# A change to a kernel

A Trainium2 kernel in raw Bass. Each change is traced through the code before it is run; then its result is given, and at the end why.

## The inputs

From the reference program:

~~~python
D_MODEL = 2048
BATCH = 1
SEQ = 256
DEPTH = 1
N_META = 16
GDN_HEADS = 16
GDN_DK = 128
GDN_DV = 128
CONV_K = 4
CHUNK = 64
FOX_HEADS = 16
FOX_DH = 128
Q_BLOCK = 128
D_FF = 4 * D_MODEL
NORM_EPS = 1e-6
GDN_QK = GDN_HEADS * GDN_DK
GDN_V = GDN_HEADS * GDN_DV
GDN_CONV_DIM = 2 * GDN_QK + GDN_V
FOX_W = FOX_HEADS * FOX_DH
IN_SPLITS = (GDN_CONV_DIM, GDN_V, GDN_HEADS, GDN_HEADS, 3 * FOX_W, FOX_HEADS, D_MODEL, D_MODEL)
N_IN = sum(IN_SPLITS)
IN_SPLIT_IDX = tuple(int(i) for i in np.cumsum(IN_SPLITS)[:-1])
DEPTH_2 = 2
N_MIXERS = 2
ROPE_THETA = 500000.0
BLOCK = 128
POS_OFFSET_MAX = 1024
NEG_INF = -1e30
MLA_HEADS = 16
MLA_Q_RANK = 512
MLA_KV_RANK = 512
MLA_NOPE = 128
MLA_ROPE = 64
MLA_V = 128
MLA_WIDTH = MLA_HEADS * MLA_V
MLA_IN = MLA_Q_RANK + MLA_KV_RANK + MLA_ROPE + MLA_WIDTH
SWA_Q_HEADS = 32
SWA_KV_HEADS = 4
SWA_GROUP = SWA_Q_HEADS // SWA_KV_HEADS
SWA_HEAD_DIM = 64
SWA_WINDOW = 128
SWA_ROPE_DIM = SWA_HEAD_DIM // 4
N_MLA = (DEPTH_2 + 1) // 2
def setup_inputs(seed=0):
    out = dict(first_inputs(seed))
    for name, value in second_inputs(seed + 1).items():
        if name != "x":
            out[name + "_2"] = value
    return out
def setup_inputs(seed=0):
    import zlib
    import numpy as np
    out = dict(_drawn_inputs(seed))
    spreads = {}
    factors = {'mix_norm_g': 4.494,
     'gdn_norm_g': 7.938,
     'fox_q_norm_g': 8.0,
     'fox_k_norm_g': 8.0,
     'mlp_norm_g': 3.083,
     'mla_q_norm_2': 8.0,
     'mla_kv_norm_2': 4.531,
     'swa_sinks_2': 4.992}
    for name, (base, spread) in spreads.items():
        noise = np.random.default_rng([zlib.crc32(name.encode()), seed]).standard_normal(out[name].shape)
        drawn = base * np.exp(spread * noise) if base else spread * noise
        out[name] = __import__('jax').numpy.asarray(drawn.astype(out[name].dtype))
    for name, factor in factors.items():
        out[name] = (out[name] * factor).astype(out[name].dtype)
    return out
~~~

## The kernel

This version passes the check below. Parts that the changes do not touch are left out, as marked.

~~~python
from contextlib import ExitStack
import numpy as np
import concourse.bass as bass
from concourse import mybir
P = 128
D = 2048
KT = D // P
META, SEQ = 16, 256
TOK = META + SEQ
HEADS = 16
FF = 4 * D
EPS = 1e-6
# ... lines 13 to 27 left out
LEVELS = (1, 2, 4, 8, 16, 32, 64)
# ... lines 29 to 38 left out
FOLD = META + P
# ... lines 40 to 76 left out
    at, parts, n = {}, [], 0
# ... lines 78 to 81 left out
        at[name] = (n, n + a.shape[1])
# ... lines 83 to 132 left out
CONST, CONST_AT = constants()
EARLY = CONST_AT["future"][0]
X_PARTS = 4
BLOCK = 2 * SEQ + 24
# ... lines 137 to 143 left out
def program(nc, stream, consts_in, vecs_in, xT_in, positions_in, rows, meta_rows, out):
    with ExitStack() as ctx:
        cursor = [-(-nc.sbuf_base // 64) * 64]
        def place(name, shape, dt=F32, at=None):
            size = int(np.prod(shape[1:])) * 4
            where = cursor[0] if at is None else at
            if at is None:
                cursor[0] += -(-size // 64) * 64
            return nc.alloc_sbuf_tensor_at(name, list(shape), dt, offset=where)
        def region(size):
            start = cursor[0]
            cursor[0] += size
            return start
        raw = place("raw", [P, RING, SLAB])
        w_hi = place("w_hi", [P, RING, SLAB], F32R)
        w_lo = place("w_lo", [P, RING, SLAB], F32R)
        u_at = region(KT * 2 * TOK * 4)
        u = place("u", [P, KT, 2, TOK], F32R, u_at)
        h_gained = place("h_gained", [P, KT, SEQ], F32, u_at)
        ya_at = region(KT * BLOCK * 4)
        def joined(name, where):
            both = place(name, [P, KT, BLOCK], F32R, where)[:, :, 0:2 * SEQ]
            return both.rearrange("p k (a n) -> p k a n", a=2)
# ... lines 167 to 169 left out
        yb_x = place("yb", [P, KT, 2, SEQ], F32R, yb_at)
        h = place("h", [P, KT, SEQ], F32, yb_at)
        mx_at = region(2 * KT * SEQ * 4)
        mx_x = place("mx", [P, KT, 2, SEQ], F32R, mx_at)
        xT = place("xT", [P, KT, TOK], F32, mx_at)
        consts_at = cursor[0]
        consts = place("consts", [P, CONST.shape[1]])
        vecs = place("vecs", [P, VEC_N])
        tokcol = place("tokcol", [P, 3, 4, 32])
        gains = place("gains", [P, 2, KT])
        top = cursor[0]
        def const(name, lo=0, hi=None, rows_=P):
            a, b = CONST_AT[name]
            return consts[0:rows_, a + lo:(b if hi is None else a + hi)]
        def vec(name, k=0, n=1):
            a = VEC_AT[name][0] + k
# ... lines 186 to 197 stand in the diff
        end_span = (top, nc.sbuf_usable_end // 64 * 64)
        bank = [ctx.enter_context(nc.psum_tensor(f"bank{b}", [P, 512], F32)) for b in range(8)]
        proj = bank[0:2]
        named = {}
        def sem(name):
            if name not in named:
                named[name] = ctx.enter_context(nc.semaphore(name.replace(" ", "_")))
            return named[name]
# ... lines 206 to 220 left out
        def split_lo(dve, phase, n, i=None, per=0):
            m, slot, _ = slab_no(phase, n, i, per)
            dve.wait_ge(hi_ready, m + 1)
            dve.tensor_tensor(w_lo[:, slot], raw[:, slot], w_hi[:, slot].bitcast(F32),
                              ALU.subtract).then_inc(lo_ready, 1)
# ... lines 226 to 245 left out
        def products(pe, phase, slab, o, x, first, last, i=None, per=0, ready=None, midway=None):
# ... lines 247 to 256 left out
        def full_tile(pe, phase, n, x, width, slab, i=None, slabs_per=0, tiles_per=0, ready=None, midway=None):
# ... lines 258 to 289 left out
        def norm_act(act):
            for k in range(KT):
# ... lines 292 to 294 left out
                act.activation(norm_sq[:, k % 4], xT[:, k], ACT.Square).then_inc(sem("norm sq"), 1)
# ... lines 296 to 298 left out
            act.activation(norm_ln[:], bank[2][:, :TOK], ACT.Ln, scale=1.0 / D,
                           bias=const("eps")).then_inc(sem("norm root"), 1)
            act.wait_ge(sem("norm root"), 1)
            act.activation(norm_rs[:], norm_ln[:], ACT.Exp, scale=-0.5).then_inc(sem("norm root"), 1)
# ... lines 303 to 327 left out
        def norm_dve(dve):
            for k in range(2, KT):
                dve.wait_ge(sem("norm sq"), k + 1)
# ... lines 331 to 339 left out
            for k in range(KT + 1):
# ... lines 341 to 345 left out
                if k:
                    dve.wait_ge(sem("norm hi"), k)
                    dve.tensor_tensor(u[:, k - 1, 1], norm_v[:, (k - 1) % 4], u[:, k - 1, 0].bitcast(F32),
                                      ALU.subtract).then_inc(sem("norm lo"), 1)
# ... lines 350 to 361 left out
        def high_part(act, norm, k):
            await_tile(act, NORM_AFTER[norm], k)
            act.activation(ux[:, k, 0], h[:, k], ACT.Copy, scale=gain(norm, k)).then_inc(sem("u hi"), 1)
        def low_part(dve, norm, k):
            dve.wait_ge(sem("u hi"), norm * KT + k + 1)
            dve.scalar_tensor_tensor(out=ux[:, k, 1], in0=h[:, k], scalar=gain(norm, k),
                                     in1=ux[:, k, 0].bitcast(F32), op0=ALU.mult,
                                     op1=ALU.subtract).then_inc(sem("u lo"), 1)
# ... lines 370 to 380 left out
                    gp.wait_ge(sem("sum"), n - 1)
# ... lines 382 to 386 left out
                    gp.wait_ge(sem("sum"), n)
                gp.tensor_tensor(late_sum[:, 0], late_sum[:, 0], late_sq[:, k % 2], ALU.add).then_inc(sem("sum"), 1)
                if norm == 1:
                    gp.wait_ge(sem("sum"), n + 1)
# ... lines 391 to 397 left out
        def total(pe, norm):
            if norm == 3:
                pe.wait_ge(sem("sum"), (norm + 1) * KT - 1)
                pe.matmul(bank[2][:, 0:SEQ], const("ones"), late_sum[:, 0], start=True, stop=False)
                pe.wait_ge(sem("norm sq"), KT + 1)
# ... lines 403 to 405 left out
            pe.wait_ge(sem("sum"), (norm + 1) * KT)
            pe.matmul(bank[2][:, 0:SEQ], const("ones"), late_sum[:, 0], start=True,
                      stop=True).then_inc(sem("total"), 1)
            if norm == 1:
                pe.wait_ge(sem("sum of gained"), KT)
                pe.matmul(bank[2][:, SEQ:2 * SEQ], const("ones"), late_sum[:, 1], start=True,
                          stop=True).then_inc(sem("total of gained"), 1)
        def root_of_total(act, norm):
# ... lines 414 to 416 left out
            act.activation(late_ln[:], bank[2][:, 0:SEQ], ACT.Ln, scale=1.0 / D,
                           bias=const("eps")).then_inc(sem("total ln"), 1)
            act.wait_ge(sem("total ln"), norm + 1 + (norm > 1))
            act.activation(late_rs[:], late_ln[:], ACT.Exp, scale=-0.5).then_inc(sem("rs"), 1)
        mt = Temps("mix", [mx_span, end_span])
        conv_in = [mt(f"conv_in_{x}", [P, 3 + TOK]) for x in "kvq"]
        kT, vT, qT = (mt(x, [P, TOK]) for x in ("kT", "vT", "qT"))
        gate_th = mt("th", [P, TOK])
        z_raw, z_silu = mt("z_raw", [P, SEQ]), mt("z_silu", [P, SEQ])
        fq, fk, fv = mt("fq", [P, SEQ]), mt("fk", [P, TOK]), mt("fv", [P, TOK])
        sq, rs_t = mt("sq", [P, TOK]), mt("rs", [P, TOK])
        ln_t = sq
        q_dec = mt("q_dec", [P, SEQ])
        row = mt("row", [P, 3, TOK])
        g_exp, decay, decay_b = mt("g_exp", [P, TOK]), mt("decay", [P, TOK]), mt("decay_b", [P, FOLD])
        g_diff, qk = mt("g_diff", [P, TOK + P]), mt("qk", [P, TOK])
        b_mat, prod = mt("b_mat", [P, FOLD]), mt("prod", [P, FOLD])
        inv, part, both = mt("inv", [P, 2, FOLD]), mt("part", [P, 2, FOLD]), mt("both", [P, 2, P])
        decay_t = part[:, 1, META:]
        k_dec, k_dec_m = mt("k_dec", [P, P]), mt("k_dec_m", [P, P])
        v_beta = mt("v_beta", [P, 2, P])
        coef_m, solve_m = mt("coef_m", [P, META, META]), mt("solve_m", [P, META])
        state, rhs, v_new = mt("state", [P, P]), mt("rhs", [P, P]), mt("v_new", [P, P])
        v_new_m = mt("v_new_m", [P, P])
        y_out = mt("y_out", [P, SEQ])
        f_bias, f_p = mt("f_bias", [P, META + P + TOK]), mt("f_p", [P, META + P + TOK])
        f_pt, f_pt_m = f_bias[:, 0:3 * P], mt("f_pt_m", [P, SEQ])
        f_v, f_v_m = mt("f_v", [P, 2, P]), mt("f_v_m", [P, P])
        col = mt("col", [P, 3, 4])
        half_beta, neg_beta_eg, to_last, neg_g, eg_col = (mt(x, [P, 3]) for x in
                                                          ("half_beta", "neg_beta_eg", "to_last", "neg_g", "eg_col"))
        eg_last = mt("eg_last", [P, 2])
        f_max, f_sum, f_inv = mt("f_max", [P, 2]), mt("f_sum", [P, 2]), mt("f_inv", [P, 2])
        FW = (META + P, TOK)
# ... lines 451 to 461 stand in the diff
            (140, "meta v"), (142, "meta state"), (142, "step", 6), (144, "k state", 0), (148, "v new", 0),
            (152, "state", 0), (167, "k state", 1), (169, "v new", 1), (171, "state", 1), (179, "o sum"))
        ACT_PLAN = (
            (29, "columns"), (56, "tanh", "v"), (64, "tanh", "q"), (65, "tanh", "k"), (65, "last tanh", "z"),
            (66, "k square"), (72, "k root"), (79, "cols"), (81, "decay"), (83, "turned"), (90, "fq square"),
            (96, "fq root"), (99, "fk square"), (105, "fk root"), (116, "soft"), (120, "f v"), (126, "q square"),
            (127, "f pt"), (127, "f out"), (141, "v new m"), (142, "state"), (149, "v new", 0), (160, "tanh", "z"), (169, "v new", 1),
# ... lines 469 to 475 stand in the diff
            (127, "inverse turned", 4), (127, "mask", 5), (127, "meta", 1), (127, "f out"), (128, "level", 5), (128, "meta", 2), (129, "inverse turned", 5), (129, "final"),
            (135, "mask", 6), (137, "level", 6), (142, "rhs", 0), (157, "state"), (160, "silu", "z"), (168, "rhs", 1), (174, "o add"),
            (182, "y"), (184, "y lo"))
        HEAD = MIX_TILES * KT
        def z_tanh(n):
            return z_silu[:] if n < HEADS else f_p[:, 0:SEQ]
        def window(plan, head, size=HEAD, count=HEADS):
            steps = [(at % size, head + 1 - at // size, step) for at, *step in plan]
            return sorted((step for step in steps if 1 <= step[1] <= count), key=lambda step: step[0])
        def windows(size, count, *plans):
            return count + max(at // size for plan in plans for at, *_ in plan)
# ... lines 487 to 496 left out
        early_sig = [[z_raw, gate_th], [conv_in[2], vT], [fk, fv]]
# ... lines 498 to 501 left out
        at = Temps("att", [mx_span, (yb_at + KT * SEQ * 4, yb_at + 2 * KT * SEQ * 4), end_span])
# ... lines 503 to 583 left out
        def _(gp):
# ... lines 585 to 604 left out
            def k_meta(n):
# ... lines 606 to 609 left out
                gp.wait_ge(sem("unit k"), n)
                gp.tensor_copy(metas[:, 0:META], kT[:, 0:META]).then_inc(sem("meta copied"), 1)
            def fox_metas(n):
                b, turn = head_tile("fv", n)
                gp.wait_ge(tile_free[b], turn + 2)
                at_ = META_AT["fv"]
                gp.tensor_copy(metas[:, at_:at_ + META], fv[:, 0:META]).then_inc(sem("meta copied"), 1)
                gp.wait_ge(sem("row inv"), n)
                for t in range(2):
                    at_ = META_AT[f"fox{t}"]
# ... lines 620 to 641 left out
            for n in range(4):
                shift = n % 2
                if n % 2 == 0:
                    step(gp.tensor_scalar(angle[:], pos_f[:], const("freq_" + ("mla", "swa")[n // 2]), None,
# ... lines 646 to 649 left out
                step(gp.tensor_scalar(turns[:], turns[:], ROUND, None, ALU.subtract))
# ... lines 651 to 661 left out
        def _(pe):
            ident = const("identity", META, META + P)
# ... lines 664 to 667 left out
            def pe_columns(n):
                if n > 1:
                    return
                pe.wait_ge(sem("scalars"), 2)
                for c, (t0, w) in enumerate(CHUNKS):
                    mm = pe.transpose(bank[3][0:w, c * P:(c + 1) * P], sc_out[:, t0:t0 + w], ident)
                mm.then_inc(sem("scalar columns"), 1)
            def ones_sum(name, n, width):
                at_ = norm_of_head(name, n)
# ... lines 677 to 684 stand in the diff
                if n > 1:
                    pe.wait_ge(sem("prod"), 6 * (n - 1))
                for t0, w in MAIN:
                    pe.matmul(bank[5][0:w, t0:t0 + w], kT[:, t0:t0 + w], kT[:, t0:t0 + w], start=True, stop=True)
                pe.matmul(bank[5][:, 0:META], kT[:, 0:P], kT[:, 0:META], start=True,
                          stop=True).then_inc(sem("kk"), 1)
            def pe_turn(n):
                pe.wait_ge(sem("unit k"), n)
# ... lines 693 to 695 left out
                pe.transpose(bank[3][0:w, 0:P], kT[:, t0:t0 + w], ident).then_inc(sem("k turned"), 1)
                pe.wait_ge(sem("silu"), 4 * n - 3)
                if n > 1:
                    pe.wait_ge(sem("v new"), 2 * (n - 1))
# ... lines 700 to 702 left out
            def pe_qk(n):
                pe.wait_ge(sem("unit k"), n)
                pe.wait_ge(sem("silu"), 4 * n - 2)
                if n > 1:
                    pe.wait_ge(sem("gdn y"), 2 * (n - 1))
                for t0, w in MAIN:
                    mm = pe.matmul(bank[6][0:w, t0:t0 + w], kT[:, t0:t0 + w], qT[:, t0:t0 + w], start=True,
                                   stop=True)
                mm.then_inc(sem("qk"), 1)
# ... lines 712 to 721 left out
            def pe_step(n, lv):
                pe.wait_ge(sem("prod"), (n - 1) * 6 + lv)
                pe.wait_ge(sem("part"), 12 * (n - 1) + 2 * lv)
                if lv == 1:
                    pe.wait_ge(sem("qk decayed"), n)
# ... lines 727 to 737 left out
            def pe_meta_v(n):
# ... lines 739 to 741 left out
                pe.transpose(bank[3][0:META, 0:P], solve_m[:, :], ident).then_inc(sem("v new m sum"), 1)
            def pe_meta_state(n):
                pe.wait_ge(sem("k dec"), 2 * n)
                pe.wait_ge(sem("v new m"), n)
                pe.matmul(bank[3][:, P:2 * P], k_dec_m[:, :], v_new_m[:, :], start=True,
                          stop=True).then_inc(sem("state sum"), 1)
            def pe_k_state(n, c):
# ... lines 749 to 755 left out
                pe.wait_ge(sem("qk decayed"), n)
# ... lines 757 to 759 left out
            def pe_v_new(n, c):
# ... lines 761 to 763 left out
                pe.matmul(bank[4][:, P:2 * P], both[:, c], rhs[:, :], start=True,
                          stop=True).then_inc(sem("v new sum"), 1)
            def pe_state(n, c):
                t0, w = MAIN[c]
                pe.wait_ge(sem("v new"), 2 * n - 1 + c)
# ... lines 769 to 771 left out
                pe.matmul(bank[6][:, c * P:(c + 1) * P], v_new[:, :], qk[:, t0:t0 + w], start=False,
                          stop=True).then_inc(sem("gdn o"), 1)
            def pe_logits(n):
                pe.wait_ge(sem("unit fk"), n)
# ... lines 776 to 966 left out
            def mla_rotate(n):
                pe.wait_ge(sem("rotated"), n)
                pe.wait_ge(sem("mla qr"), n)
                pe.matmul(bank[6][:, :SEQ], const("turn_mla"), q_rope[:], start=True, stop=True).then_inc(
# ... lines 971 to 1012 left out
            for t in range(SWA_KV_TILES):
                full_tile(pe, "swa_kv", t, ux_seq, 2 * SEQ, 2 * t, ready=("u lo", 3 * KT, 1),
                          midway=None if t else lambda: total(pe, 2))
                if 1 <= t <= 2:
                    await_tile(pe, "swa_kv", t - 1)
                    pe.wait_ge(sem("rotated"), SWA_K_TURNS - 1 + 4 * (t - 1))
                    pe.matmul(bank[6][:, :SEQ], const("turn_swa"), k_two[:, t - 1], start=True, stop=True).then_inc(
# ... lines 1020 to 1045 left out
            def swa_rotate(n):
                await_tile(pe, "swa", 2 * n - 2)
                pe.wait_ge(sem("rotated"), SWA_Q_ROTATED + n - 1)
                pe.matmul(bank[6][:, :SEQ], const("turn_swa"), q_s[:, n % 2], start=True, stop=True).then_inc(
# ... lines 1050 to 1090 left out
        def _(act):
# ... lines 1092 to 1096 left out
            act.activation(sc_t[1][:], sc_t[0][:], ACT.Exp, scale=-1.0).then_inc(sem("sc act"), 1)
            act.activation(sc_rate[:], vec("a_log"), ACT.Exp).then_inc(sem("sc act"), 1)
            act.wait_ge(sem("sc act"), 2)
            act.activation(sc_t[2][:], sc_t[1][:], ACT.Ln, bias=1.0).then_inc(sem("sc act"), 1)
            act.activation(sc_t[3][:], sc_x[:], ACT.Tanh, scale=0.5).then_inc(sem("sc act"), 1)
            def act_columns(n):
                if n > 1:
                    return
                act.wait_ge(sem("scalar columns"), 1)
# ... lines 1106 to 1109 left out
            def square(name, n, src, width, pre):
                act.activation(sq[:, :width], src, ACT.Square, scale=pre).then_inc(sem("length sq"), 1)
            def root(name, n, width, scale, last_unit, eps="eps"):
                at_ = norm_of_head(name, n)
                act.wait_ge(sem("length sum"), at_)
                if name == "gdn k" and n > 1:
                    act.wait_ge(sem("length rs"), at_ - 1)
                act.activation(ln_t[:, :width], bank[2][:, :width], ACT.Ln, scale=scale,
                               bias=const(eps)).then_inc(sem("length ln"), 1)
                if last_unit[1]:
                    act.wait_ge(sem(last_unit[0]), last_unit[1])
                act.wait_ge(sem("length ln"), at_)
                act.activation(rs_t[:, :width], ln_t[:, :width], ACT.Exp, scale=-0.5).then_inc(
                    sem("length rs"), 1)
            def act_tanh(n, x):
# ... lines 1125 to 1130 left out
                if n * 4 - 4 + c:
                    act.wait_ge(sem("silu"), n * 4 - 4 + c)
                if x == "z":
                    if n == HEADS:
                        act.wait_ge(sem("fox p turned"), n - 1)
                    elif n > 1:
                        act.wait_ge(sem("gdn y"), 2 * (n - 1))
                    act.activation(z_tanh(n), z_raw[:], ACT.Tanh, scale=0.5).then_inc(sem("silu tanh"), 1)
                else:
                    y = {"v": vT, "q": qT, "k": kT}[x]
                    first = META if x == "q" else 0
                    act.activation(gate_th[:, first:], y[:, first:], ACT.Tanh, scale=0.5).then_inc(sem("silu tanh"), 1)
                if x == ("k" if n < HEADS else "z"):
                    act.preload_act_table_set("natural_log_exp_and_others")
# ... lines 1145 to 1152 stand in the diff
                act.activation(fq[:], qT[:, META:], ACT.Square, scale=P * EPS ** 0.5).then_inc(sem("q squared"), 1)
            def act_fq_square(n):
                b, turn = head_tile("fq", n)
                act.wait_ge(tile_free[b], turn + 2)
                act.wait_ge(sem("length rs"), norm_of_head("gdn k", n))
                square("fox q", n, fq[:], SEQ, 1.0)
            def act_fk_square(n):
                b, turn = head_tile("fk", n)
                act.wait_ge(tile_free[b], turn + 2)
                act.wait_ge(sem("length rs"), norm_of_head("fox q", n))
                square("fox k", n, fk[:], TOK, 1.0)
# ... lines 1164 to 1170 stand in the diff
                if n > 1:
                    act.wait_ge(sem("neg beta eg"), n - 1)
                    act.wait_ge(sem("state"), 2 * (n - 1))
                act.activation(half_beta[:], col[:, :, 0], ACT.Copy, scale=0.5).then_inc(sem("cols"), 1)
                act.activation(neg_g[:], col[:, :, 1], ACT.Copy, scale=-1.0).then_inc(sem("cols"), 1)
                act.activation(eg_col[:], col[:, :, 1], ACT.Exp).then_inc(sem("cols"), 1)
                for c, (t0, w) in enumerate(CHUNKS[:2]):
                    act.activation(to_last[:, c:c + 1], col[:, c, 1:2], ACT.Exp, scale=-1.0,
                                   bias=row[:, 1, t0 + w - 1:t0 + w]).then_inc(sem("cols"), 1)
# ... lines 1180 to 1184 left out
            def act_decay(n):
                act.wait_ge(sem("cols"), 6 * n)
                act.wait_ge(sem("g diff"), 2 * n)
                if n > 1:
                    act.wait_ge(sem("qk decayed"), n - 1)
                    act.wait_ge(sem("decay beta"), n - 1)
                    act.wait_ge(sem("b mat"), 4 * (n - 1))
                    act.wait_ge(sem("step"), 6 * (n - 1))
                for c, (t0, w) in enumerate(CHUNKS):
                    act.activation(decay[:, t0:t0 + w], g_diff[:, t0:t0 + w], ACT.Exp,
                                   bias=neg_g[:, c:c + 1]).then_inc(sem("decay"), 1)
                act.activation(decay_t, g_diff[:, TOK:], ACT.Exp, bias=col[:, 2, 1:2]).then_inc(sem("decay"), 1)
            def act_turned(n):
# ... lines 1198 to 1201 left out
                act.activation(k_dec[:, :], bank[3][:, 0:P], ACT.Copy, scale=to_last[:, 1:2]).then_inc(sem("k dec"), 1)
# ... lines 1203 to 1205 left out
                for c in range(2):
                    act.activation(v_beta[:, c], bank[4][:, c * P:(c + 1) * P], ACT.Copy,
                                   scale=half_beta[:, c + 1:c + 2]).then_inc(sem("v beta"), 1)
            def act_v_new_m(n):
                act.wait_ge(sem("v new m sum"), n)
                act.activation(v_new_m[0:META, :], bank[3][0:META, 0:P], ACT.Copy).then_inc(sem("v new m"), 1)
# ... lines 1212 to 1214 left out
            def act_v_new(n, c):
                act.wait_ge(sem("v new sum"), 2 * n - 1 + c)
                act.activation(v_new[:], bank[4][:, P:2 * P], ACT.Copy).then_inc(sem("v new"), 1)
            def act_y_hi(n):
                act.wait_ge(sem("gdn y"), 2 * n)
# ... lines 1220 to 1227 left out
            def act_soft(n):
# ... lines 1229 to 1231 left out
                if n == HEADS:
                    act.wait_ge(sem("silu"), 4 * n)
# ... lines 1234 to 1237 left out
            def act_f_pt(n):
# ... lines 1239 to 1252 left out
                act.activation(k_dec_m[0:META, :], turned["k"], ACT.Copy,
                               scale=to_last[0:META, 0:1]).then_inc(sem("k dec"), 1)
# ... lines 1255 to 1288 left out
            def gate_tanh(t):
# ... lines 1290 to 1292 left out
                act.activation(x, x, ACT.Tanh, scale=0.5).then_inc(sem("silu tanh"), 1)
# ... lines 1294 to 1310 left out
            def mix_high(i):
                k = slice(i, i + 1)
                act.wait_ge(sem("mix v"), i + 1)
                act.activation(mx_x[:, k, 0, :], mix_v[:, None, :], ACT.Copy, scale=0.5).then_inc(sem("mix hi"), 1)
# ... lines 1315 to 1329 left out
            def matrix_split(phase, norm, turns=(), begun=False):
# ... lines 1331 to 1343 left out
                else:
                    await_tile(act, phase, KT - 1)
                    act.activation(both_rs[:], h[:, KT - 1], ACT.Square).then_inc(sem("norm sq"), 1)
# ... lines 1347 to 1380 left out
            def c_root(g):
                act.wait_ge(sem("c sum"), (g + 1) * RT)
                act.activation(norm_ln[:, :SEQ], bank[2][:, :SEQ], ACT.Ln, scale=1.0 / MLA_RANK,
                               bias=const("eps")).then_inc(sem("c root"), 1)
# ... lines 1385 to 1393 left out
            for t in range(MLA_IN_TILES):
                ahead("mla_in", 2 * t + 2)
                if t == 0:
                    root_of_total(act, 1)
                    act.wait_ge(sem("gained"), 2)
                    act.activation(late_ln[:], late_sq[:, 0], ACT.Ln, scale=1.0 / D,
                                   bias=const("eps")).then_inc(sem("total ln"), 1)
# ... lines 1401 to 1489 left out
            def swa_exp(n, s):
                exps(HEADS + 2 * n - 1 + s, s)
                act.activation(exp_sink[s][:], row_max[s][:], ACT.Exp,
                               bias=vec("sinks", 2 * n - 2 + s)).then_inc(sem("head e"), 1)
# ... lines 1494 to 1515 left out
        def _(dve):
# ... lines 1517 to 1527 left out
            dve.tensor_scalar(sc_x[:], proj[b][:, 0:TOK], vec("bias"), None, ALU.add).then_inc(tile_free[b], 1)
# ... lines 1529 to 1558 left out
            def dve_conv(n, x):
# ... lines 1560 to 1562 left out
                if n > 1:
# ... lines 1564 to 1566 left out
                    elif x == "q":
                        dve.wait_ge(sem("qk"), n - 1)
                        dve.wait_ge(sem("q squared"), n - 1)
# ... lines 1570 to 1581 left out
            def dve_silu(n, x):
                c = "vqkz".index(x)
                dve.wait_ge(sem("silu tanh"), n * 4 - 3 + c)
                if x == "z":
                    if n > 1:
                        dve.wait_ge(sem("gdn y"), 2 * n - 2)
                    dve.scalar_tensor_tensor(out=z_silu[:], in0=z_tanh(n), scalar=1.0, in1=z_raw[:],
                                             op0=ALU.add, op1=ALU.mult).then_inc(sem("silu"), 1)
# ... lines 1590 to 1592 left out
                dve.scalar_tensor_tensor(out=y[:, first:], in0=gate_th[:, first:], scalar=1.0, in1=y[:, first:], op0=ALU.add,
                                         op1=ALU.mult).then_inc(sem("silu"), 1)
            def dve_g_diff(n):
                if n > 1:
                    dve.wait_ge(sem("cols"), 6 * (n - 1))
                    dve.wait_ge(sem("prod sum"), 7 * (n - 1))
                    dve.wait_ge(sem("decay"), 4 * (n - 1))
# ... lines 1600 to 1605 left out
                dve.tensor_tensor(g_diff[:, 0:TOK], row[:, 1], const("future"), ALU.add).then_inc(sem("g diff"), 1)
                dve.tensor_tensor(g_diff[:, TOK:], const("past"), row[:, 1, FOLD:], ALU.subtract).then_inc(
                    sem("g diff"), 1)
            def unit(name, n, y, width, scalar, done):
                dve.wait_ge(sem("length rs"), norm_of_head(name, n))
                dve.scalar_tensor_tensor(out=y[:, :width], in0=y[:, :width], scalar=scalar,
                                         in1=rs_t[:, :width], op0=ALU.mult, op1=ALU.mult).then_inc(sem(done), 1)
            def dve_fox_bias(n):
# ... lines 1614 to 1617 left out
                for t in range(2):
                    dve.scalar_tensor_tensor(out=f_bias[:, F_AT[t]:F_AT[t] + FW[t]], in0=row[:, 2, 0:FW[t]],
                                             scalar=col[:, t + 1, 2:3], in1=const(f"fox{t}"), op0=ALU.subtract,
                                             op1=ALU.subtract, reverse1=True).then_inc(sem("fox bias"), 1)
            def dve_decay_b(n):
                dve.wait_ge(sem("decay"), 4 * n)
# ... lines 1624 to 1626 left out
                dve.tensor_tensor(decay_b[:], decay[:, 0:FOLD], row[:, 0, 0:FOLD], ALU.mult).then_inc(
                    sem("decay beta"), 1)
            def dve_b_mat(n):
                dve.wait_ge(sem("decay beta"), n)
                dve.wait_ge(sem("decay"), 4 * n)
                dve.wait_ge(sem("col"), n)
                dve.wait_ge(sem("kk"), n)
# ... lines 1634 to 1647 left out
                dve.tensor_tensor(inv[:, 0, META:], const("identity", META), prod[:, META:], ALU.add).then_inc(
# ... lines 1649 to 1652 left out
            def dve_q_dec(n):
# ... lines 1654 to 1656 left out
                dve.wait_ge(sem("silu"), 4 * n - 2)
                dve.wait_ge(sem("g exp"), n)
                if n > 1:
                    dve.wait_ge(sem("gdn o"), 2 * (n - 1))
                dve.tensor_tensor(q_dec[:], qT[:, META:], g_exp[:, META:], ALU.mult).then_inc(sem("q dec"), 1)
            def dve_qk(n):
                dve.wait_ge(sem("qk"), n)
                dve.wait_ge(sem("decay"), 4 * n)
                if n > 1:
                    dve.wait_ge(sem("gdn o"), 2 * (n - 1))
                dve.tensor_tensor(qk[:, META:], bank[6][:, META:TOK], decay[:, META:],
                                  ALU.mult).then_inc(sem("qk decayed"), 1)
# ... lines 1669 to 1672 left out
            def dve_level(n, lv):
                last = lv + 1 == len(LEVELS)
# ... lines 1675 to 1700 left out
            def dve_meta(n, part_):
                if part_ == 0:
                    dve.wait_ge(sem("silu"), 4 * n - 3)
                    if n > 1:
                        dve.wait_ge(sem("v new m sum"), n - 1)
                    dve.scalar_tensor_tensor(out=solve_m[:], in0=vT[:, 0:META], scalar=0.5, in1=row[:, 0, 0:META],
                                             op0=ALU.mult, op1=ALU.mult).then_inc(sem("meta step"), 1)
                    dve.wait_ge(sem("fox bias"), 2 * n)
                    dve.wait_ge(sem("decay beta"), n)
# ... lines 1710 to 1714 left out
                for j in (range(2), range(2, 9), range(9, META - 1))[part_]:
                    dve.wait_ge(sem("meta step"), META * (n - 1) + 1 + j)
                    dve.scalar_tensor_tensor(out=solve_m[:, j + 1:], in0=coef_m[:, j, j + 1:],
                                             scalar=solve_m[:, j:j + 1], in1=solve_m[:, j + 1:], op0=ALU.mult,
                                             op1=ALU.subtract, reverse1=True).then_inc(sem("meta step"), 1)
            def dve_final(n):
                dve.wait_ge(sem("inverse"), 11 * n - 4)
                dve.wait_ge(sem("step t"), 6 * n - 1)
                if n > 1:
                    dve.wait_ge(sem("v new sum"), 2 * (n - 1))
                dve.tensor_tensor(both[:, 0], bank[7][:, META:FOLD], const("upper"), ALU.mult).then_inc(
                    sem("inverse"), 1)
                dve.tensor_tensor(both[:, 1], inv[:, 1, META:], const("upper"), ALU.mult).then_inc(
                    sem("inverse"), 1)
            def dve_rhs(n, c):
# ... lines 1730 to 1732 left out
                if 2 * n - 2 + c:
                    dve.wait_ge(sem("v new sum"), 2 * n - 2 + c)
                dve.scalar_tensor_tensor(out=rhs[:], in0=bank[4][:, 0:P], scalar=neg_beta_eg[:, c + 1:c + 2],
                                         in1=v_beta[:, c], op0=ALU.mult, op1=ALU.add).then_inc(sem("rhs"), 1)
            def dve_state(n):
                dve.wait_ge(sem("state sum"), 2 * n)
                dve.wait_ge(sem("state"), 2 * n - 1)
# ... lines 1740 to 1747 stand in the diff
                dve.wait_ge(sem("length rs"), norm_of_head("gdn o", n))
                if n > 1:
                    dve.wait_ge(sem("ya lo"), n - 1)
                    dve.wait_ge(sem("ya hi"), n - 1)
                dve.scalar_tensor_tensor(out=y_out[:], in0=bank[6][:, 0:SEQ], scalar=vec("gdn_norm"),
                                         in1=rs_t[:, :SEQ], op0=ALU.mult, op1=ALU.mult).then_inc(
                                             sem("gdn y"), 1)
                dve.wait_ge(sem("gdn y"), 2 * n - 1)
                dve.wait_ge(sem("silu"), n * 4)
                dve.scalar_tensor_tensor(out=y_out[:], in0=y_out[:], scalar=0.5, in1=z_silu[:], op0=ALU.mult,
                                         op1=ALU.mult).then_inc(sem("gdn y"), 1)
            def dve_y_lo(n):
                dve.wait_ge(sem("ya hi"), n)
                dve.tensor_tensor(ya_x[:, bass.ts(n - 1, 1), 1, :], y_out[:, None, :],
                                  ya_x[:, bass.ts(n - 1, 1), 0, :].bitcast(F32), ALU.subtract).then_inc(
                                      sem("ya lo"), 1)
            def dve_logits(n):
                dve.wait_ge(sem("fox s"), n)
                dve.wait_ge(sem("fox bias"), 2 * n)
# ... lines 1767 to 1780 left out
            def dve_f_out(n):
                dve.wait_ge(sem("yb hi"), n)
                dve.tensor_tensor(yb_x[:, bass.ts(n - 1, 1), 1, :], bank[3][:, None, 0:SEQ],
                                  yb_x[:, bass.ts(n - 1, 1), 0, :].bitcast(F32), ALU.subtract).then_inc(
                                      sem("yb lo"), 1)
# ... lines 1786 to 1792 stand in the diff
                         "logits": dve_logits, "soft": dve_soft, "f out": dve_f_out, "rhs": dve_rhs,
                         "state": dve_state, "y": dve_y, "y lo": dve_y_lo}
            def mix_stream(head, upto, done):
                for k in range(done, upto):
                    if k % HALF_KT == 0 and k < HEAD and (head or k >= KT):
                        split_lo(dve, "mix", head * MB + k // HALF_KT + 2)
                    if k in (z_out, fq_out):
                        x = "z" if k == z_out else "fq"
                        await_slab(dve, "mix", head * MB + 2 * ORDER[x] + 1)
                        if head:
                            dve.wait_ge(sem("silu" if x == "z" else "fox s"), (4 if x == "z" else 1) * head)
                            if x == "fq":
                                dve.wait_ge(sem("length sq"), norm_of_head("gdn o", head))
                        b, _ = tile_no("mix", head * MIX_TILES + ORDER[x])
                        sum_halves((z_raw if x == "z" else fq)[:], b).then_inc(tile_free[b], 1)
            def sum_halves(o, b):
                return dve.tensor_reduce(o, proj[b][:].rearrange("p (a n) -> p n a", a=2), AX.X, ALU.add)
            z_out, fq_out = ((ORDER[x] + 1) * KT + 1 for x in ("z", "fq"))
            def gate_out(t):
                await_slab(dve, "merge", 2 * t + 1)
                b, _ = tile_no("merge", t)
                if t < EARLY_GATES:
# ... lines 1815 to 1845 left out
            def mix_low(i):
                k = slice(i, i + 1)
                dve.wait_ge(sem("mix hi"), i + 1)
                dve.scalar_tensor_tensor(out=mx_x[:, k, 1, :], in0=mix_v[:, None, :], scalar=0.5,
                                         in1=mx_x[:, k, 0, :].bitcast(F32), op0=ALU.mult,
                                         op1=ALU.subtract).then_inc(sem("mix lo"), 1)
            for t in range(EARLY_GATES, len(MERGE)):
# ... lines 1853 to 1865 left out
                dve.wait_ge(sem("silu tanh"), 4 * HEADS + 2 * i + side + 1)
                dve.scalar_tensor_tensor(out=x[:], in0=gate_tile(("gate a", "gate b")[side], i), scalar=1.0, in1=x[:],
                                         op0=ALU.add, op1=ALU.mult).then_inc(sem("silu"), 1)
                if side:
                    dve.wait_ge(sem("silu"), 4 * HEADS + 2 * i + 2)
# ... lines 1871 to 1912 left out
            def up_tile(q, s, i=None):
# ... lines 1914 to 1926 left out
                dve.tensor_tensor(ya_x[:, t, 1, :], sum_t[:, s, None, :], ya_x[:, t, 0, :].bitcast(F32),
                                  ALU.subtract).then_inc(sem("hidden lo"), 1)
# ... lines 1929 to 1945 left out
            def c_low(g):
                for k in range(RT):
                    dve.wait_ge(sem("c hi"), g * RT + k + 1)
                    dve.tensor_tensor(c_x[:, g * RT + k, 1], c_raw[:, g * RT + k],
                                      c_x[:, g * RT + k, 0].bitcast(F32), ALU.subtract).then_inc(sem("c lo"), 1)
# ... lines 1951 to 2137 left out
def lay_out(i):
# ... lines 2139 to 2205 left out
    bias, a_log = np.zeros((P, 1), f32), np.zeros((P, 1), f32)
# ... lines 2207 to 2232 left out
~~~

## The check

Each version is built for the chip and then run in the instruction-level simulator with its race detector on. The run must end, and the outputs must be finite and agree with the reference within bounds. A version can fail by a data race, a semaphore race, a deadlock, NaN or inf, wrong values, a read of memory that it has not written, or a refusal by the build. The simulator fills memory that was never written with NaN and refuses most reads of bytes that still belong to an earlier tile.

## Change 1, to the kernel above

~~~diff
--- before.py
+++ after.py
@@ -186,12 +186,13 @@
             return vecs[:, a:a + n]
         class Temps:
             def __init__(self, tag, spans):
-                self.tag, self.spans = tag, [list(s) for s in spans]
+                self.tag, self.spans, self.at = tag, [list(s) for s in spans], {}
             def __call__(self, name, shape, dt=F32):
                 size = -(-int(np.prod(shape[1:])) * 4 // 64) * 64
                 for s in self.spans:
                     if s[0] + size <= s[1]:
                         s[0] += size
+                        self.at[name] = s[0] - size
                         return nc.alloc_sbuf_tensor_at(f"{self.tag}_{name}", list(shape), dt, offset=s[0] - size)
                 raise AssertionError((self.tag, name))
         mx_span = (mx_at, mx_at + 2 * KT * SEQ * 4)
@@ -451,11 +452,14 @@
         F_AT = (0, META + P)
         META_AT = {"k": 0, "fv": 32, "fox0": 64, "fox1": 96}
         metas = mt("metas", [P, P])
+        ones_r = place("ones_r", [P, P], F32R, consts_at + 4 * CONST_AT["ones"][0])
+        k_sq_hi = place("k_sq_hi", [P, TOK], F32R, mt.at["qk"])
+        k_sq_lo = place("k_sq_lo", [P, TOK], F32R, mt.at["th"])
         MB = 2 * MIX_TILES
         def norm_of_head(name, n):
             return n * 4 - 3 + ("gdn k", "fox q", "fox k", "gdn o").index(name)
         PE_PLAN = (
-            (28, "columns"), (73, "k sum"), (80, "turn"), (82, "qk"), (83, "kk"), (96, "fq sum"), (97, "transpose"),
+            (28, "columns"), (74, "k sum"), (80, "turn"), (82, "qk"), (83, "kk"), (96, "fq sum"), (97, "transpose"),
             (101, "prod", 1), (104, "fk sum"), (107, "step", 1), (110, "turn inverse", 1), (110, "prod", 2), (112, "step", 2),
             (115, "turn inverse", 2), (115, "prod", 3), (116, "logits"), (116, "turn v"), (117, "step", 3), (124, "turn inverse", 3), (124, "prod", 4), (124, "turn p"),
             (125, "step", 4), (128, "turn inverse", 4), (128, "prod", 5), (128, "fox out"), (131, "step", 5), (135, "turn inverse", 5), (135, "prod", 6),
@@ -469,7 +473,7 @@
             (176, "o square"), (180, "o root"), (185, "y hi"))
         DVE_PLAN = (
             (36, "conv", "v"), (49, "conv", "q"), (51, "silu", "v"), (60, "conv", "k"), (62, "silu", "q"),
-            (63, "silu", "k"), (71, "unit k"), (72, "g diff"), (72, "fox bias"), (76, "last silu", "z"), (84, "decay b"),
+            (63, "silu", "k"), (66, "k rest"), (71, "unit k"), (72, "g diff"), (72, "fox bias"), (76, "last silu", "z"), (84, "decay b"),
             (86, "b mat"), (92, "qk"), (96, "level", 0), (98, "mask", 1), (99, "q dec"), (103, "unit fq"),
             (105, "unit fk"), (108, "level", 1), (112, "inverse turned", 1), (112, "mask", 2), (112, "level", 2), (114, "inverse turned", 2), (114, "mask", 3),
             (114, "logits"), (119, "level", 3), (120, "soft"), (120, "inverse turned", 3), (120, "mask", 4), (127, "level", 4), (127, "meta", 0),
@@ -677,8 +681,12 @@
                 pe.wait_ge(sem("length sq"), at_)
                 if at_ > 1:
                     pe.wait_ge(sem("length ln"), at_ - 1)
-                squares = gate_th if name == "gdn k" else sq
-                pe.matmul(bank[2][:, :width], const("ones"), squares[:, :width], start=True,
+                if name == "gdn k":
+                    pe.matmul(bank[2][:, :width], ones_r[:], k_sq_hi[:], start=True, stop=False)
+                    pe.matmul(bank[2][:, :width], ones_r[:], k_sq_lo[:], start=False,
+                              stop=True).then_inc(sem("length sum"), 1)
+                    return
+                pe.matmul(bank[2][:, :width], const("ones"), sq[:, :width], start=True,
                           stop=True).then_inc(sem("length sum"), 1)
             def pe_kk(n):
                 pe.wait_ge(sem("unit k"), n)
@@ -1145,8 +1153,9 @@
             def act_k_square(n):
                 act.wait_ge(sem("silu"), n * 4 - 1)
                 if n > 1:
-                    act.wait_ge(sem("length sq"), norm_of_head("gdn o", n - 1))
-                act.activation(gate_th[:], kT[:], ACT.Square, scale=0.5).then_inc(sem("length sq"), 1)
+                    act.wait_ge(sem("gdn o"), 2 * (n - 1))
+                act.activation(k_sq_hi[:], kT[:], ACT.Square, scale=0.5).then_inc(sem("squared"), 1)
+                act.activation(gate_th[:], kT[:], ACT.Square, scale=0.5).then_inc(sem("squared"), 1)
             def act_q_square(n):
                 act.wait_ge(sem("silu"), n * 4 - 2)
                 act.wait_ge(sem("fox s"), n)
@@ -1164,7 +1173,7 @@
             def act_o_square(n):
                 act.wait_ge(sem("gdn o"), 2 * n)
                 act.wait_ge(sem("length rs"), norm_of_head("fox k", n))
-                act.activation(sq[:, :SEQ], bank[6][:, 0:SEQ], ACT.Square).then_inc(sem("o squared"), 1)
+                act.activation(sq[:, :SEQ], bank[6][:, 0:SEQ], ACT.Square).then_inc(sem("squared"), 1)
             def act_cols(n):
                 act.wait_ge(sem("col"), n)
                 act.wait_ge(sem("row in"), n * 16)
@@ -1740,8 +1749,12 @@
                 dve.scalar_tensor_tensor(out=state[:], in0=state[:], scalar=eg_last[:, 0:1],
                                          in1=bank[3][:, P:2 * P], op0=ALU.mult,
                                          op1=ALU.add).then_inc(sem("state"), 1)
+            def dve_k_rest(n):
+                dve.wait_ge(sem("squared"), 3 * n - 1)
+                dve.tensor_tensor(k_sq_lo[:], gate_th[:], k_sq_hi[:].bitcast(F32), ALU.subtract).then_inc(
+                    sem("length sq"), 1)
             def dve_o_add(n):
-                dve.wait_ge(sem("o squared"), n)
+                dve.wait_ge(sem("squared"), 3 * n)
                 dve.wait_ge(sem("q squared"), n)
                 dve.tensor_tensor(sq[:, :SEQ], sq[:, :SEQ], fq[:], ALU.add).then_inc(sem("length sq"), 1)
             def dve_y(n):
@@ -1786,7 +1799,7 @@
             steps_dve = {"conv": dve_conv, "final": dve_final, "meta": dve_meta, "silu": lambda n, x: (x != "z" or n < HEADS) and dve_silu(n, x),
                          "last silu": lambda n, x: n == HEADS and dve_silu(n, x), "g diff": dve_g_diff, "fox bias": dve_fox_bias,
                          "unit k": lambda n: unit("gdn k", n, kT, TOK, 0.5, "unit k"), "b mat": dve_b_mat,
-                         "o add": dve_o_add,
+                         "o add": dve_o_add, "k rest": dve_k_rest,
                          "q dec": dve_q_dec, "qk": dve_qk, "level": dve_level, "inverse turned": dve_inverse_turned, "decay b": dve_decay_b, "mask": dve_mask,
                          "unit fq": lambda n: unit("fox q", n, fq, SEQ, vec("fox_q"), "unit fq"),
                          "unit fk": lambda n: unit("fox k", n, fk, TOK, vec("fox_k"), "unit fk"),
~~~

### Trace

1. The diff, hunk by hunk.
- `Temps` records each temp's offset in `self.at`.
- New F32R aliases: `ones_r` on the "ones" columns of `consts`, `k_sq_hi` on `qk`, `k_sq_lo` on `th` (`gate_th`). No new space is taken.
- `PE_PLAN`: "k sum" moves from 73 to 74.
- `DVE_PLAN`: gains `(66, "k rest")`.
- `ones_sum` for "gdn k": two F32R matmuls into `bank[2]`, the second incrementing "length sum".
- `act_k_square`: the wait "length sq" becomes "gdn o"; two Squares, into `k_sq_hi` and `gate_th`, each incrementing "squared".
- `act_o_square`: increments "squared" instead of "o squared".
- New `dve_k_rest`: waits "squared" `3n-1`, writes `k_sq_lo`, increments "length sq". `dve_o_add` waits "squared" `3n`.
- `steps_dve` gains "k rest".

2. Window arithmetic. `HEAD = MIX_TILES * KT`. `MIX_TILES` is left out; the tiles k, v, q, z, fq, fk, fv suggest 7 and `HEAD = 112`, which the plans fit. `window` then gives `n = head + 1 - at // size`. In window `head`, position 66 holds "k square" of head+1, and 176 % 112 = 64 holds "o square" of head. ScalarE order: o square(n-1) at 64, tanh q(n) at 64, tanh k(n) at 65, k square(n) at 66, o root(n-1) at 68, k root(n) at 72. VectorE order: o add(n-1) and silu q(n) at 62, silu k(n) at 63, k rest(n) at 66, y(n-1) at 70, unit k(n) at 71.

3. Counts on "squared". Head 1: two k squares give 1, 2; `dve_k_rest(1)` waits 2. o square(1) gives 3; `dve_o_add(1)` waits 3. Head 2: 4, 5, wait 5; then 6, wait 6. Head 16: 46, 47, wait 47; 48, wait 48. All increments come from ScalarE, whose queue the Trainium skill, "PSUM — Partial Sum Buffer", calls strict FIFO. Could k square(n) pass o square(n-1) to supply count `3(n-1)`? k square(n) waits "silu" `4n-1`, raised by silu k(n), which VectorE issues after o add(n-1) has passed its wait on `3(n-1)`. The counts agree.

4. Counts on "length sq". Per head: gdn k (now VectorE), fox q and fox k (ScalarE), gdn o (VectorE). Value `4n-3` follows `4(n-1)` from o add(n-1), and both increments are now on VectorE in program order. That is why the removed wait `act.wait_ge(sem("length sq"), norm_of_head("gdn o", n - 1))` is no longer needed: it ordered a ScalarE increment behind a VectorE one. fq square waits "length rs" of gdn k, which follows value `4n-3` through the PE sum. Each value has one source.

5. Deadlock? k rest(n) needs k square(n), which needs silu k(n) (earlier on VectorE) and "gdn o" `2(n-1)`. o square(n-1), earlier on ScalarE, already waits `2 * n` of its own head, the same value. PE "k sum" at 74 waits on k rest at 66. Steps behind k rest on VectorE (y at 70, unit k at 71) feed nothing that k square waits on. No cycle forms.

6. `k_sq_hi` on the bytes of `qk`, 272 × 4 = 1088 bytes per partition, the same shape.
- Last reader of `qk(n-1)`: the `pe_state` matmul incrementing "gdn o"; the new wait `2 * (n - 1)` covers it.
- Next writer: `dve_qk(n)` waits "qk" n; `pe_qk` waits "unit k" n, behind "length rs", "length sum" and so the second new matmul. The same skill page says matmuls complete in program order, so the first matmul's read of `k_sq_hi` is done too.
- `qk` is read at `t0:t0+w` of `MAIN` and `dve_qk` writes `qk[:, META:]` every head, so those columns are rewritten under their own name before the read.

7. `gate_th` and `k_sq_lo`. k square(n) waits silu k(n), the last reader of `gate_th`. `dve_k_rest` reads `gate_th` and writes the same bytes exactly in place with `tensor_tensor`; both inputs start at partition 0. The next writer of `gate_th` is tanh v(n+1), waiting "silu" `4n`, and standing on ScalarE behind k root(n), which waited "length sum" `4n-3`. The PE read of `k_sq_lo` is thus finished. Every later read of `gate_th[:, first:]` follows a tanh write of the same columns.

8. `bank[2]`. The first matmul has `start=True`, the second accumulates over the same 272 columns, within one bank. `pe.wait_ge(sem("length ln"), at_ - 1)` keeps them behind the Ln read of o root(n-1). The two are adjacent on PE, so no other `start=True` falls between them. Numerically hi + lo restores the square and 1.0 is exact.

9. Two adjacent ScalarE Squares read `kT` and write different buffers. `unit k` rewrites `kT` only after "length rs". No hazard.

10. `ones_r`: who writes these bytes under this name? `place("ones_r", [P, P], F32R, consts_at + 4 * CONST_AT["ones"][0])` creates the tensor. Its only uses are the two new matmuls, both reads. The diff adds no DMA, copy or memset into it. The bytes are filled as `consts`, an F32 tensor loaded from `consts_in`, and `consts` stays live: `total` and `ones_sum` still read `const("ones")`. The load lines are left out, but they are unchanged by the diff and so cannot name `ones_r`. Every other alias printed is written under its own name first: `k_sq_hi` by ScalarE, `k_sq_lo` by VectorE, `mx_x` by `mix_high`. `ones_r` is the exception.

11. Two consequences follow from step 10.
- In the run, the first matmul of `ones_sum("gdn k", 1)` reads bytes that still belong to `consts`. The simulator refuses most reads of bytes owned by an earlier tile. This happens at head 1, on every schedule, if that rule covers tensors placed at a fixed offset.
- At the build, an F32R matmul operand has as its only producer a write of F32 data. The Trainium skill, "DMA: Bandwidth & Descriptors", states that a DMA into a float32r destination is a cast, possible only from GpSimd, so F32R is treated as a distinct type that a producer rounds into. Every other printed F32R operand is written as F32R by an engine. Whether the build rejects a consumer fed by an unrounded F32 writer, the Trainium skill does not say.

12. Weighing. Semaphore counts, buffer reuse and PSUM use close in steps 3 to 9. The open fault is `ones_r`, read with no writer under its name or type. A build refusal over the F32R producer would come first but rests on an unstated rule. The refused read of bytes belonging to `consts` rests on the stated check and would be met at the first "k sum". A pass is possible if aliases share ownership of their bytes. The forecast is the refused read.

Verdict before the run: it reads memory that it has not written, or goes out of bounds (chance of passing: 40 in 100).

### Result

The version read memory that it had not written, or went out of bounds.

~~~text
RuntimeError: Attempt to read data for sbuf tensor ones_r_126 (id: 83) accessed memory that's potentially conflicting with
  - consts_60 (line 152, 
~~~

## Why change 1 failed

Another version passed the same check. Against the failing version:

~~~diff
--- before.py
+++ after.py
@@ -452,7 +452,7 @@
         F_AT = (0, META + P)
         META_AT = {"k": 0, "fv": 32, "fox0": 64, "fox1": 96}
         metas = mt("metas", [P, P])
-        ones_r = place("ones_r", [P, P], F32R, consts_at + 4 * CONST_AT["ones"][0])
+        ones_r = place("ones_r", [P, P], F32R, mt.at["both"])
         k_sq_hi = place("k_sq_hi", [P, TOK], F32R, mt.at["qk"])
         k_sq_lo = place("k_sq_lo", [P, TOK], F32R, mt.at["th"])
         MB = 2 * MIX_TILES
@@ -678,7 +678,7 @@
                 mm.then_inc(sem("scalar columns"), 1)
             def ones_sum(name, n, width):
                 at_ = norm_of_head(name, n)
-                pe.wait_ge(sem("length sq"), at_)
+                pe.wait_ge(sem("length sq"), at_ + n)
                 if at_ > 1:
                     pe.wait_ge(sem("length ln"), at_ - 1)
                 if name == "gdn k":
@@ -1750,6 +1750,9 @@
                                          in1=bank[3][:, P:2 * P], op0=ALU.mult,
                                          op1=ALU.add).then_inc(sem("state"), 1)
             def dve_k_rest(n):
+                if n > 1:
+                    dve.wait_ge(sem("v new"), 2 * (n - 1))
+                dve.tensor_copy(ones_r[:], const("ones")).then_inc(sem("length sq"), 1)
                 dve.wait_ge(sem("squared"), 3 * n - 1)
                 dve.tensor_tensor(k_sq_lo[:], gate_th[:], k_sq_hi[:].bitcast(F32), ALU.subtract).then_inc(
                     sem("length sq"), 1)
@@ -1815,7 +1818,7 @@
                         if head:
                             dve.wait_ge(sem("silu" if x == "z" else "fox s"), (4 if x == "z" else 1) * head)
                             if x == "fq":
-                                dve.wait_ge(sem("length sq"), norm_of_head("gdn o", head))
+                                dve.wait_ge(sem("length sq"), norm_of_head("gdn o", head) + head)
                         b, _ = tile_no("mix", head * MIX_TILES + ORDER[x])
                         sum_halves((z_raw if x == "z" else fq)[:], b).then_inc(tile_free[b], 1)
             def sum_halves(o, b):
~~~

The failing version places `ones_r` at `consts_at + 4 * CONST_AT["ones"][0]`, inside `consts`, and no instruction writes it under that name. The bytes are filled as `consts` and stay owned by it. The first reader in plan order is `pe.matmul(bank[2][:, :width], ones_r[:], k_sq_hi[:], start=True, stop=False)` at "k sum" of head 1; the message names the pair, `ones_r_126` and `consts_60`, but not the instruction. The deciding rule is the simulator's, stated with the check and confirmed by the message: most reads of bytes that still belong to an earlier tile are refused, this matmul's among them. In its printed lines the kernel before the change reads these bytes only as `const("ones")`, the owner's name.

The repair moves `ones_r` onto `mt.at["both"]` and writes it every head with `dve.tensor_copy(ones_r[:], const("ones"))`. The wait on "v new" `2 * (n - 1)` puts that copy behind the previous head's last `pe_v_new` read of `both`. The copy also increments "length sq", making five increments per head, so `ones_sum` waits `at_ + n`: 5n-3 for "gdn k" (2, 7, 77), which is the count after `k_sq_lo` is written. This cures the fault, since `ones_r` now has its own writer ahead of the read.

On a chip the aliased bytes would hold the loaded ones and are only read; whether an F32R operand filled as F32 does harm is open (not run).

The trace in hindsight. Step 10 decided it: `ones_r` has two readers and no writer under its name. One detail of step 2 is false: `window` sorts by position alone and keeps plan order among equals, so with its `HEAD = 112` tanh q(n) stands ahead of o square(n-1) at 64 on ScalarE, and silu q(n) ahead of o add(n-1) at 62 on VectorE. Nothing later in the trace rests on the order of those ties. The message settles both doubts of steps 11 and 12 for this kernel: the build did not refuse `ones_r`, whose bytes were filled as F32 under the name `consts`, and the ownership rule does cover tensors placed at a fixed offset. Step 2 guessed `MIX_TILES` as 7, step 6 relied on the left-out `MAIN`, and step 10 on the left-out load of `consts`. The build doubt in step 11 was a guess; it vanishes in the passing version, where VectorE writes `ones_r`. The "squared" counts and the `k_sq_hi` and `k_sq_lo` aliases stand unchanged in the passing version.

To carry over. When a change places a new tensor name at a fixed offset over a live buffer in order to read it under another dtype, find the instruction that writes those bytes under the new name before its first read. For most reads, data loaded under the old name does not count for the simulator.
